# A change to a kernel

A Trainium2 kernel in raw Bass. Each change is traced through the code before it is run; then its result is given, and at the end why.

## The inputs

From the reference program:

~~~python
D_MODEL = 1024
BATCH = 1
SEQ = 256
DEPTH = 2
N_A = DEPTH // 2
N_B = DEPTH - N_A
HEAD_DIM = 64
CHUNK = 128
N_SG = 12
SG_WIDTH = N_SG * HEAD_DIM
DIL_PAIRS = ((128, 1), (512, 4), (2048, 16))
HEADS_PER_DIL = 4
N_DIL_HEADS = HEADS_PER_DIL * len(DIL_PAIRS)
DIL_Q_WIDTH = N_DIL_HEADS * HEAD_DIM
DIL_OUT_WIDTH = HEADS_PER_DIL * HEAD_DIM
N_MEM = 256
MEM_HEADS = 4
MEM_WIDTH = MEM_HEADS * HEAD_DIM
N_EXPERTS = 16
N_EXPERT_GROUPS = 4
EXPERTS_PER_GROUP = N_EXPERTS // N_EXPERT_GROUPS
TOP_K = 2
D_EXPERT = 1024
MOE_BLOCK = 128
ALPHA = (2 * DEPTH) ** 0.25
BETA = (8 * DEPTH) ** -0.25
LN_EPS = 1e-5
ATT_SCALE = 1.0 / math.sqrt(HEAD_DIM)
RET_HEADS = 8
RET_DK = 64
RET_DV = 128
RET_CHUNK = 128
RET_THETA = 10000.0
DSA_HEADS = 8
DSA_DIM = 64
ROT_DIM = DSA_DIM // 4
ROPE_THETA = 500000.0
IDX_HEADS = 4
IDX_DIM = 64
TOPK_MAX = 256
Q_BLOCK = 128
RWKV_HEADS = 8
RWKV_DIM = 64
DECAY_LORA = 64
AAA_LORA = 64
GATE_LORA = 128
RWKV_GN_EPS = 64e-5
D_FF = 2816
RMS_EPS = 1e-6
def setup_inputs(seed=0):
    out = dict(first_inputs(seed))
    for name, value in second_inputs(seed + 1).items():
        if name != "x":
            out[name + "_2"] = value
    return out
def setup_inputs(seed=0):
    import zlib
    import numpy as np
    out = dict(_drawn_inputs(seed))
    spreads = {}
    factors = {'sg_ln_g': 7.659,
     'sg_ln_b': 3.231,
     'norm_ffa_2': 2.7,
     'rwkv_w2_2': 8.0,
     'rwkv_a0_2': 2.848,
     'rwkv_k_k_2': 26.378,
     'rwkv_k_a_2': 5.21,
     'rwkv_ln_w_2': 16.819,
     'rwkv_ln_b_2': 23.986,
     'norm_ffb_2': 4.198,
     'norm_final_2': 22.842}
    for name, (base, spread) in spreads.items():
        noise = np.random.default_rng([zlib.crc32(name.encode()), seed]).standard_normal(out[name].shape)
        drawn = base * np.exp(spread * noise) if base else spread * noise
        out[name] = __import__('jax').numpy.asarray(drawn.astype(out[name].dtype))
    for name, factor in factors.items():
        out[name] = (out[name] * factor).astype(out[name].dtype)
    return out
~~~

## The kernel

This version passes the check below. Parts that the changes do not touch are left out, as marked.

~~~python
from contextlib import ExitStack
import math
import numpy as np
import concourse.bass as bass
from concourse import mybir
F32 = mybir.dt.float32
F32R = mybir.dt.float32r
I32 = mybir.dt.int32
ALU = mybir.AluOpType
ACT = mybir.ActivationFunctionType
AX = mybir.AxisListType
P = 128
D = 1024
KC = D // P
# ... lines 15 to 36 left out
LN_EPS, RMS_EPS, GN_EPS = 1e-5, 1e-6, 64e-5
SCALE = 1.0 / math.sqrt(HD)
NEG = -1e30
PAD_LOW = -3e38
MARK = 3e38
DECAY = math.exp(-0.5)
# ... lines 43 to 49 stand in the diff
DQ, DKV, DKI = 3072, 3584, 3840
RW = 4036
GATE = 5828
RW_CHUNKS = 14
PV_ROWS = {"rwkv_mu": 14, "rwkv_a0": 4, "rwkv_k_k": 4, "rwkv_k_a": 4, "rwkv_r_k": 4,
# ... lines 55 to 60 left out
PV_STEP = P // LAYERS
TURN = {
    "moe0": {
# ... lines 64 to 66 left out
        ("g", "jobs"): 48, ("g", "pieces"): 24, ("g", "half"): 18,
        ("sp", "jobs"): 48,
    },
    "moe1": {
# ... lines 71 to 73 left out
        ("g", "jobs"): 48, ("g", "pieces"): 24, ("g", "half"): 18,
# ... lines 75 to 77 left out
def constants():
# ... lines 79 to 81 left out
    one = {}
    one["ident"] = np.eye(P, dtype=f)
    one["before"] = (s < t).astype(f)
    one["ones"] = np.ones((P, P), f)
    one["zeros"] = np.zeros((P, P), f)
    one["iota"] = np.broadcast_to(np.arange(CAP, dtype=f), (P, CAP))
    one["causal_qp"] = (s <= t).astype(f)
    q = (i[:, None, None] + P * np.arange(T)[None, :, None])
    k = np.arange(SEQ)[None, None, :]
    one["reldist"] = (k - q).astype(f).reshape(P, -1)
    for d in DILATIONS:
        ok = (k <= q) & ((q - k) % d == 0) & ((q - k) // d <= DIL_WINDOW)
        one[f"dil{d}"] = np.where(ok, 0.0, NEG).astype(f).reshape(P, -1)
    two = {}
    two["ident"] = one["ident"]
# ... lines 97 to 104 left out
    while m < CH:
        lv.append(((sc // (2 * m) == tc // (2 * m)) & (sc % (2 * m) < m) & (tc % (2 * m) >= m)).astype(f))
# ... lines 107 to 123 left out
    for part in (one, two):
        at, n, cols = {}, 0, []
        for name, v in part.items():
            at[name] = (n, n + v.shape[1])
            n += v.shape[1]
            cols.append(np.ascontiguousarray(v, f))
        out.append((at, np.ascontiguousarray(np.concatenate(cols, 1))))
    return out
class Counter:
    def __init__(self, semaphore, step=1, start=0):
        self.semaphore, self.step, self.n, self.base = semaphore, step, start, 0
    def value(self, n):
        v = n * self.step
        return v if isinstance(self.base, int) and self.base == 0 else self.base + v
# ... lines 138 to 142 left out
class Ring:
# ... lines 144 to 149 left out
    def value(self, turn, step=1):
        v = turn * step
        return v if isinstance(self.rounds, int) and self.rounds == 0 else self.rounds * step + v
def build(nc, a, out, regions=("A", "moe0", "B", "moe1", "two"), layers_two=LAYERS):
    (c1_at, _), (c2_at, _) = constants()
    NC = max(max(v[1] for v in c1_at.values()), max(v[1] for v in c2_at.values()))
    with ExitStack() as ctx:
# ... lines 157 to 160 left out
        def sb_twice(name, shape):
# ... lines 162 to 164 left out
            return x, nc.alloc_sbuf_tensor_at(name + "_parts", shape, F32R, offset=at)
        ring, ring_parts = sb_twice("weight_ring", [P, SLOTS, 2048])
        X = sb("x_tok", [P, T, D])
        XT, XH = sb_twice("x_chan", [P, KC, SEQ])
        H, H_parts = sb_twice("h_tok", [P, T, D])
        GB = sb("norm_gain_bias", [P, 2, D])
        C = sb("tables", [P, NC + 512])
# ... lines 172 to 174 left out
        def view(at, *shape, of=W):
            size = int(np.prod(shape))
            assert at + size <= ARENA, (at, shape)
            v = of[:, at:at + size]
            if len(shape) == 2:
                v = v.rearrange("p (a b) -> p a b", b=shape[1])
            elif len(shape) == 3:
                v = v.rearrange("p (a b c) -> p a b c", b=shape[1], c=shape[2])
            elif len(shape) == 4:
                v = v.rearrange("p (a b c d) -> p a b c d", b=shape[1], c=shape[2], d=shape[3])
            return v
        class Layout:
            def __init__(self, at=0):
                self.at = at
            def __call__(self, *shape, of=W):
                v = view(self.at, *shape, of=of)
                self.at += int(np.prod(shape))
                return v
        def tab(at, name, *shape):
            lo, hi = at[name]
            v = C[:, lo:hi]
# ... lines 196 to 198 left out
        ident = tab(c1_at, "ident")
# ... lines 200 to 206 left out
        RING_OF = {"A": RAW, "moe0": EXPERT_SLOTS, "B": RAW, "moe1": EXPERT_SLOTS, "two": RAW}
        SEMS = {r: stage_semaphores("_" + r, slots) for r, slots in RING_OF.items()}
        s_full, s_free, s_slot, s_acc_full, s_acc_free, s_used, s_v2p, s_a2p, s_v2a, s_a2v = SEMS["A"]
        def use(semaphores):
            nonlocal s_full, s_free, s_slot, s_acc_full, s_acc_free, s_used, s_v2p, s_a2p, s_v2a, s_a2v
            s_full, s_free, s_slot, s_acc_full, s_acc_free, s_used, s_v2p, s_a2p, s_v2a, s_a2v = semaphores
# ... lines 213 to 219 left out
        s_exp = sem("sparse_exponentials")
# ... lines 221 to 224 left out
        s_spare = [sem(f"spare_rows_loaded{i}") for i in range(SPARES)]
        s_load = {n: sem(f"loaded_{n}") for n in
                  ("norms", "x", "mem", "tables1", "tables2", "ident", "sgw", "router", "brouter", "gb", "rows", "lora", "w0")}
        s_out = sem("stored")
        block = ctx.enter_context(nc.Block())
        class Engine:
# ... lines 231 to 271 left out
            def leave(self, turns):
                steps = TURN[self.tag]
                for k, v in self.all():
# ... lines 275 to 283 left out
                    else:
                        v.base = self.fold(turns, per * v.step, self.old[k]) if per else self.old[k]
            def fold(self, turns, per, old):
                if isinstance(turns, int) and isinstance(old, int):
# ... lines 288 to 293 left out
            def high(self, in_h=False):
# ... lines 295 to 297 left out
                before = self.in_high.get(buf)
                self.in_high[buf] = self.jobs.n
                return buf, before
            def skip(self, k=1):
                self.pieces.n += k
            def take(self):
                return self.pieces.take()[0]
            def filled(self):
                return self.pieces.value((self.pieces.n - 1) // BANKS + 1)
# ... lines 307 to 310 left out
        class Tensor(Engine):
# ... lines 312 to 320 left out
            def transposes(self, blocks):
                b = self.take()
                self.e.wait_ge(s_free[b], self.emptied())
                for lo, src, rows, cols in blocks:
                    last = nc.tensor.transpose(ps[0:cols, b, lo:lo + rows], src, ident[0:rows, 0:rows])
                last.then_inc(s_full[b], 1)
                return b
            def to_channels(self, src, n_chunks, first=0):
                for c in range(first, n_chunks, 2):
                    self.transposes([(j * SEQ + t * P, src[:, t, (c + j) * P:(c + j + 1) * P], P, P)
                                     for j in range(min(2, n_chunks - c)) for t in range(T)])
            def gemm_tok(self, act, kc=KC, n=BLK, col=0, width=None, slot=None, first_inc=None):
                if slot is None:
                    slot = self.job()
                    self.e.wait_ge(s_slot[slot], self.landed())
# ... lines 336 to 338 left out
                w = ring[:, slot, :kc * width].rearrange("p (k n) -> p k n", n=width)
# ... lines 340 to 346 left out
                return slot
            def gemm_chan(self, act, ready=None):
                slot = self.job()
                self.e.wait_ge(s_slot[slot], self.landed())
                b = self.take()
                self.e.wait_ge(s_free[b], self.emptied())
                w = ring[:, slot, :].rearrange("p (k n) -> p k n", n=BLK)
# ... lines 354 to 360 left out
        class Stream(Engine):
            before = None
            def stage(self, name):
                if name != "A":
                    self.before = (s_used, self.jobs)
                super().stage(name)
            def wait_slot(self, held=()):
                if self.jobs.n > self.jobs.size:
                    self.e.wait_ge(s_used, self.in_use())
                elif held:
# ... lines 371 to 375 left out
                    self.e.wait_ge(used, n if isinstance(r, int) and r == 0 else r * old.size + n)
            def load(self, src, n, width):
                s, r = self.jobs.take()
                self.wait_slot(() if self.before is None else (s,))
                self.e.dma_start(ring[:, s, :n * width].rearrange("p (k n) -> p k n", n=width),
                                 src.rearrange("(k p) n -> p k n", p=P)).then_inc(s_slot[s], 16)
            def in_use(self):
                n = self.jobs.n
                r = self.jobs.rounds
                return n if isinstance(r, int) and r == 0 else r * self.jobs.size + n
            def blocks(self, w, lo, hi):
                for c in range(lo, hi, BLK):
                    self.load(w[:, c:min(c + BLK, hi)], KC, min(BLK, hi - c))
            def empty(self, jobs):
                for _ in range(jobs):
                    s, r = self.jobs.take()
                    self.e.wait_ge(s_used, self.in_use())
                    self.e.sem_inc(s_slot[s], 16)
            def pad(self):
                self.empty(-self.jobs.n % self.jobs.size)
        class Relay(Engine):
            def freed(self, jobs=1, pieces=1):
# ... lines 398 to 401 left out
                self.e.sem_inc(s_used, jobs)
            def pad(self):
# ... lines 404 to 406 left out
                if k:
# ... lines 408 to 410 left out
                    self.e.sem_inc(s_used, k)
# ... lines 412 to 428 left out
        def tiny(*shape):
            size = int(np.prod(shape))
            lo = tiny_at[0]
            tiny_at[0] += size
            assert tiny_at[0] <= 1152
            r = small[:, lo:lo + size]
# ... lines 435 to 445 left out
        CAT, CAT_H = view(lay.at, KC, SEQ), lay(KC, SEQ, of=W_parts)
        CAT_L, X_L, MEM_H, MEM_L = (view(lo, KC, SEQ, of=W_parts) for lo in (3584, 5632, 0, 7680))
# ... lines 448 to 452 left out
        lay = Layout(after_mem)
        XG, PM, PG, PGT = lay(KC, P), lay(T, P), lay(T, P), lay(SEQ)
        work = lay.at
        SILU, HG, HT, YD = lay(2, 2 * BLK), lay(D), lay(KC, P), lay(D)
        EXPERT_ROWS = [ring[:, i, :].rearrange("p (k n) -> p k n", n=D) for i in range(SLOTS)] + \
# ... lines 458 to 465 stand in the diff
        SGB = tiny(N_SG)
        NORMS = (("ln1_g", 0), ("ln1_b", 0), ("ln1_g", 1), ("ln1_b", 1), ("ln2_g", 0), ("ln2_b", 0))
        NORM_COLS = tiny(len(NORMS) * KC)
        NORM_ROWS = sb("norm_rows", [len(NORMS) * KC, P])
        TOP2, LOW2, BEST = tiny(T * GROUPS, 2), tiny(T * GROUPS, 2), tiny(T * GROUPS)
# ... lines 471 to 481 left out
        ones_t = tab(c1_at, "ones")
        BUF = {"scores": SBUFF, "ptr": PTR}
        B_X_L, B_CAT_L = view(0, KC, SEQ, of=W_parts), view(11776, 4, SEQ, of=W_parts)
        DIL_P = view(5632, 4, T, SEQ)
        DIL_BIAS = [view(lo, T, SEQ) for lo in (2560, 3072, *range(7680, 9728, 512), *range(18432, 21504, 512))]
        DIL_RATES = view(7680, 3, 2 * SEQ)
# ... lines 488 to 495 left out
        pe, v, s, g, sp = (Tensor(nc.tensor, "pe"), Lanes(nc.vector, "v"), Lanes(nc.scalar, "s"),
                           Relay(nc.gpsimd, "g"), Stream(nc.sync, "sp"))
# ... lines 498 to 500 left out
        def copy_channels(en, mine, dst, n_chunks, gain=None, bias=None):
            for i, c in enumerate(range(0, n_chunks, 2)):
                if i % 2 != mine:
                    en.skip()
                    continue
# ... lines 506 to 508 left out
                for j in range(m):
                    src, o = ps[:, b, j * SEQ:(j + 1) * SEQ], dst[:, c + j, :]
                    if gain is not None:
                        if mine:
                            last = nc.vector.tensor_scalar(o, src, gain[:, c + j:c + j + 1], bias[:, c + j:c + j + 1],
                                                           ALU.mult, ALU.add)
                        else:
                            last = nc.scalar.activation(o, src, ACT.Identity, scale=gain[:, c + j:c + j + 1],
                                                        bias=bias[:, c + j:c + j + 1])
                    elif mine:
                        last = nc.vector.tensor_copy(o, src)
                    else:
                        last = nc.scalar.activation(o, src, ACT.Copy)
                last.then_inc(s_free[b], 1)
        def pe_turn_tokens(src=H, ready=None):
            entry = pe.pieces.n
            banks = [pe.take() for _ in range(KC // 2)]
            for t in range(T):
                pe.e.wait_ge(ready or s_v2p, pe.c["x" if ready else "v2p"].next())
                for i, b in enumerate(banks):
                    if t == 0:
                        pe.e.wait_ge(s_free[b], pe.pieces.value((entry + i) // BANKS + 1))
                    for j in range(2):
                        c = 2 * i + j
                        last = nc.tensor.transpose(ps[:, b, j * SEQ + t * P:j * SEQ + (t + 1) * P],
                                                   src[:, t, c * P:(c + 1) * P], ident)
# ... lines 535 to 550 left out
        def v_scores(heads, probs, bias=None, settle=True):
            for h in heads:
                b = v.take()
                v.e.wait_ge(s_full[b], v.filled())
                if bias is None:
# ... lines 556 to 558 left out
                    continue
# ... lines 560 to 568 left out
            if bias is not None:
# ... lines 570 to 599 left out
        def pe_values(heads, probs, val, out_head, first, final, bank0=4):
            if first:
# ... lines 602 to 604 left out
            for h in heads:
                total[out_head(h)] = total.get(out_head(h), 0) + 1
            def values(h, i, n):
# ... lines 608 to 610 left out
                for jt in range(T):
                    last = pe.mm(at, val(h, jt), BUF["ptr"][:, i % 2, jt, :], start=(jt == 0 and o not in done_in),
                                 stop=(jt == T - 1 and done_in.get(o, 0) == total[o] - 1))
                done_in[o] = done_in.get(o, 0) + 1
                return last
            held = None
            for i, h in enumerate(heads):
# ... lines 618 to 626 left out
        def s_values(heads):
            for i, h in enumerate(heads):
# ... lines 629 to 678 left out
        def s_load_gb(gain, bias, n, wait=True):
            if wait:
                s.e.wait_ge(s_v2a, s.c["v2a"].next())
            for j, x in enumerate((gain, bias) if bias is not None else (gain,)):
                s.e.dma_start(GB[:, j, 0:n], x.partition_broadcast(P)).then_inc(s_load["gb"], 16)
# ... lines 684 to 721 left out
        left = {}
        def v_left(t):
            b, full, count, free = left[t]
            v.e.wait_ge(full, count)
# ... lines 726 to 730 left out
        def v_add_experts(l, between=None):
            for t in range(T):
                v.e.wait_ge(SEMS[f"moe{l}"][3], t + 1)
# ... lines 734 to 801 left out
        def s_a():
            s.e.dma_start(C[:, 0:P], a["tables1"][:, 0:P]).then_inc(s_load["ident"], 16)
            s.e.dma_start(H[:, :, :], a["mem"].rearrange("(t p) n -> p t n", p=P)).then_inc(s_load["mem"], 16)
# ... lines 805 to 839 left out
        def v_a():
# ... lines 841 to 874 left out
            v_norm(UG[:, :, SG:2 * SG], SG, LN_EPS, GB[:, 0, 0:SG], GB[:, 1, 0:SG])[-1].then_inc(s_v2p, 1)
# ... lines 876 to 922 left out
        def sp_a():
# ... lines 924 to 927 left out
            sp.e.dma_start(C[:, P:a["tables1"].shape[1]], a["tables1"][:, P:]).then_inc(s_load["tables1"], 16)
# ... lines 929 to 953 left out
        def pe_turned(probs):
            pe.e.wait_ge(s_exp, pe.c["exp"].next())
# ... lines 956 to 1041 left out
        def s_b():
# ... lines 1043 to 1075 left out
            def exponential(h):
# ... lines 1077 to 1080 left out
                last.then_inc(s_exp, 1)
# ... lines 1082 to 1111 left out
        def v_b():
            v.stage("B")
# ... lines 1114 to 1134 left out
            dist = tab(c1_at, "reldist", SEQ)
            def biases(heads):
                for h in heads:
                    nc.vector.scalar_tensor_tensor(DIL_BIAS[h], dist, slopes[h],
                                                   tab(c1_at, f"dil{DILATIONS[h // DIL_OUT]}", SEQ), ALU.mult, ALU.add)
# ... lines 1140 to 1156 left out
            def softmax_head(h):
                b = v.take()
                v.e.wait_ge(s_full[b], v.filled())
                if h >= 2:
                    v.e.wait_ge(s_exp, v.c["exp"].next())
# ... lines 1162 to 1181 left out
            v.e.wait_ge(s_exp, v.c["exp"].next(2))
# ... lines 1183 to 1230 left out
        def g_b():
            g.stage("B")
# ... lines 1233 to 1248 left out
        def sp_b():
            sp.stage("B")
# ... lines 1251 to 1258 left out
            return en.e.snap(more * (PAIRS // 2) + (PAIRS // 2 - 1))
        def later_pair(en, i):
            return i if isinstance(i, int) else en.e.snap(i & (PAIRS - 1))
        def loops(en, l, steps, body):
            with en.e.Fori(0, steps) as i:
# ... lines 1264 to 1269 stand in the diff
            pe.e.wait_ge(s_load["router"], 16)
            pe.e.wait_ge(s_load["tables1"], 16)
            b = pe.take()
            pe.e.wait_ge(s_free[b], pe.emptied())
            for t in range(T):
# ... lines 1275 to 1281 left out
            zeros = tab(c1_at, "zeros")
# ... lines 1283 to 1288 left out
            before = tab(c1_at, "before")
# ... lines 1290 to 1292 left out
            pe.mm(ps[:, b, 32:48], ones_t, E01[:, 0, :], start=True, stop=False)
            pe.mm(ps[:, b, 32:48], ones_t, E01[:, 1, :], start=False, stop=True).then_inc(s_full[b], 1)
            def pair_rows(x, k):
                return x.rearrange("p (j q k) -> p j k q", q=P, k=2)[:, k // 2, k % 2, :]
            def two_pieces():
                opened = [pe.take() for _ in range(2)]
# ... lines 1299 to 1320 stand in the diff
                if j < 3:
                    last.then_inc(s_half, 1)
            def gather(i):
                b = pe.take()
                pe.e.wait_ge(s_free[b], pe.emptied())
                for kk in range(4):
                    for t in range(T):
                        last = pe.mm(ps[:, b, kk * P:(kk + 1) * P], pair_rows(X[:, t, :], i * 4 + kk), PM[:, t, :],
# ... lines 1329 to 1333 left out
            def begin(gathered):
                read(gathered[0])
                gate = two_pieces()
                step(0, gate, XG)
                return gate, gathered[1]
            def rest(begun, first=False):
                gate, second_half = begun
                up = two_pieces()
                step(0, up, XG)
# ... lines 1343 to 1349 stand in the diff
                pe.e.wait_ge(s_v2p, pe.c["v2p"].next())
                gathered = [] if last else [gather(0)]
                turned = []
                for i in range(2):
                    read(up_piece + i)
                    pe.transposes([(jj * P, pair_rows(HG, i * 4 + jj), P, P) for jj in range(4)])
                    turned.append(pe.pieces.n - 1)
                if not last:
                    gathered.append(gather(1))
                for t in range(T):
                    pe.transposes([(0, PG[:, t, :], P, P)])
                for piece in turned:
                    read(piece)
# ... lines 1363 to 1369 stand in the diff
                def scatter(t, half):
                    return pe.mm(ps[:, 4 + 2 * t + half, :], PGT[:, t * P:(t + 1) * P],
                                 YD[:, half * 512:(half + 1) * 512], start=False, stop=last, skip_group_check=True)
                if last:
                    for half in range(2):
                        read(down_piece + half)
                    for t in range(T):
                        scatter(t, 0)
                        scatter(t, 1).then_inc(s_acc_full, 1)
                else:
                    for half in range(2):
                        read(down_piece + half)
                        for t in range(T):
                            scatter(t, half)
                return gate
            pe.e.wait_ge(s_v2p, pe.c["v2p"].next())
            rest(begin([gather(0), gather(1)]), True)
            rest(down(first=True))
            def body(i):
                for _ in range(2):
                    rest(down())
            loops(pe, l, later_pairs(pe), body)
            down(last=True)
        def s_moe(l):
# ... lines 1394 to 1405 left out
            def pair(last):
                s.other_jobs(24)
                for half in range(2):
                    b = s.take()
                    s.e.wait_ge(s_full[b], s.filled())
                    nc.scalar.activation(SILU[:, half, :], ps[:, b, :], ACT.Silu).then_inc(s_free[b], 1)
                s.skip(2)
                if not last:
                    evict(flat(XG[:, 0:4, :]))
                evict(flat(HT[:, 0:4, :]))
                s.skip(1 if last else 2)
                for t in range(T):
                    evict(PGT[:, t * P:(t + 1) * P])
                evict(YD[:, 0:512])
                s.skip()
# ... lines 1421 to 1426 stand in the diff
                    pair(False)
            loops(s, l, later_pairs(s), body)
            pair(True)
        def v_moe(l):
            v.stage(f"moe{l}")
# ... lines 1432 to 1517 left out
            iota = tab(c1_at, "iota")
            def places(pr):
                cols = bass.ds(pr * 2, 2)
# ... lines 1521 to 1539 left out
            def pair(i, last):
# ... lines 1541 to 1548 left out
                for half in range(2):
                    b = v.take()
                    v.e.wait_ge(s_full[b], v.filled())
                    gate = v.pieces.n - 3
                    v.e.wait_ge(s_free[gate % BANKS], v.read_out(gate))
                    nc.vector.tensor_tensor(HG[:, half * 512:(half + 1) * 512], SILU[:, half, :], ps[:, b, :],
                                            ALU.mult).then_inc(s_free[b], 1)
                v.skip(1 if last else 2)
                evict(flat(HT[:, 4:8, :]))
                if not last:
                    evict(flat(XG[:, 4:8, :]))
# ... lines 1560 to 1569 left out
            evict(flat(XG[:, 4:8, :]))
            pair(0, False)
            def body(i):
                for k in range(2):
                    pair(i * 2 + (1 + k), False)
            loops(v, l, later_pairs(v), body)
            pair(PAIRS - 1, True)
# ... lines 1577 to 1592 stand in the diff
                g.freed(2, 2)
                g.freed(2, 2)
# ... lines 1595 to 1601 stand in the diff
                    down()
                    gate_and_up()
            loops(g, l, later_pairs(g), body)
            down(last=True)
        def sp_moe(l):
            sp.stage(f"moe{l}")
            used, old = sp.before
            def rows_of_expert(w, e, j, pr):
                src = a[w][l, bass.ds(pr * 2 + e, 1), j * 2 * P:(j + 1) * 2 * P, :]
                sp.e.lower_val(src.offset * 4)
                return src.rearrange("o (p k) n -> p (o k) n", p=P)
            def one(w, e, j, pr):
                sl, r = sp.jobs.take()
                src = rows_of_expert(w, e, j, pr)
                sp.wait_slot()
                sp.e.dma_start(EXPERT_ROWS[sl], src).then_inc(s_slot[sl], 16)
            def gate_and_up(pr):
                for j in range(4):
                    for w in ("w_gate", "w_up"):
                        for e in range(2):
                            one(w, e, j, pr)
            def down(pr, first=0):
                for j in range(first, 4):
# ... lines 1625 to 1654 stand in the diff
                sp.enter(f"moe{l}", (i, 1))
                for k in range(2):
                    down(later_pair(sp, i * 2 + (1 + k)))
                    gate_and_up(later_pair(sp, i * 2 + (2 + k)))
            sp.leave(steps)
            down(PAIRS - 1)
# ... lines 1661 to 1665 left out
        LORA, G2 = GB[:, 1, 0:512], GB[:, 1, 512:1024]
        W0B = C[:, NC:NC + 512]
# ... lines 1668 to 1671 left out
        AH, AL, XL = (lay(n, SEQ, of=W_parts) for n in (D_FF // P, D_FF // P, KC))
# ... lines 1673 to 1679 left out
        RQKT, RTMP = lay(T, D), lay(4, T, 4, 32)
        RVT, RGT, QKT, STM, RO = lay(T, D), lay(T, D), lay(KC, SEQ), lay(4, 384), lay(T, D)
        YTL = view(8704, KC, SEQ, of=W_parts)
        XLM = lay(KC, SEQ, of=W_parts)
        DT, DTMP, DTV = lay(T, D), lay(4, T, 16, 8), lay(T, HD)
        lay = Layout(branch)
        DCT = lay(KC, SEQ)
        IS, RL, WORKD, MASK = lay(T, SEQ), lay(T, SEQ), lay(T, SEQ), lay(T, SEQ)
        DPRB, DSB, DPTR = lay(DH, T, SEQ), lay(2, T, SEQ), lay(4, T, SEQ)
        TOP8, RCP_TOK = tiny(T, 8), tiny(T, DH)
        RATES = view(branch + KC * SEQ, 2, SEQ)
        lay = Layout()
        WR_, WK_, LR, WA, KKN, LWT, PI, IPI = (lay(4, SEQ), lay(4, SEQ), lay(2, SEQ), lay(4, SEQ), lay(4, SEQ),
                                               lay(T, 512), lay(4, SEQ), lay(4, SEQ))
        MT = view(0, 2 * WH, 4 * CH)
# ... lines 1695 to 1698 left out
        TOK = [lay(T, 512), view(5632, T, 512), view(6656, T, 512)]
# ... lines 1700 to 1704 left out
        YTS, MTMPS = YO, view(7680, T, BLK)
        GATES_S = [view(lo, T, BLK) for lo in (15360, 15872, 4608, 5120)]
        YOH, YOL = view(11264, 4, SEQ, of=W_parts), view(12288, 4, SEQ, of=W_parts)
        GATES_W = view(4096, T, D)
        AM, YM = view(4096, 2 * WH, CH), view(14336, 2 * WH, CH)
        XM = BK[:, 0].rearrange("p a b -> p (a b)").rearrange("p (i n) -> p i n", n=CH)
        lo = 8192 + (1 + 1 + 1 + 2 + 2 + 3) * 1024
        XTM = view(lo, 2 * WH, CH)
        def pv(name, n=None):
            lo = PV_AT[name]
            return PV[:, lo:lo + PV_ROWS[name]]
        def v_rms(between=None):
            for t in range(T):
# ... lines 1718 to 1720 left out
                nc.vector.tensor_scalar(H[:, t, :], X[:, t, :], RSTD[:, t:t + 1], None, ALU.mult).then_inc(s_v2p, 1)
                if t == 0 and between is not None:
                    between()
        def s_rate(t):
            s.e.wait_ge(s_x, s.c["x"].next())
            nc.scalar.activation(H[:, t, :], X[:, t, :], ACT.Square, accum_out=SS[:, t:t + 1])
            s.sync()
            nc.scalar.activation(RSTD[:, t:t + 1], SS[:, t:t + 1], ACT.Sqrt, bias=EPS[:, :],
                                 scale=1.0 / D).then_inc(s_root_known, 1)
# ... lines 1730 to 1734 left out
        def s_part_high(in_h=False):
# ... lines 1736 to 1738 left out
            if before:
                s.e.wait_ge(s_used, RAW + before)
# ... lines 1741 to 1752 left out
        def s_ahead(*loads):
            for m in loads:
                s_part_high()
                s.other_jobs(whole_after.get(m, 0))
        def v_ahead(*loads):
            for m in loads:
                v_part_low()
                v.other_jobs(whole_after.get(m, 0))
# ... lines 1761 to 1764 left out
        def pe_tok(act, entry=None, first_inc=None, late=None):
# ... lines 1766 to 1768 left out
            for t in range(T):
                for k in range(KC):
                    if entry is not None and t == 0:
                        chunk_ready(entry, k)
                    if late is not None and t == 0 and k == KC - 2:
# ... lines 1774 to 1787 left out
        def pe_chan(act, entry=None):
# ... lines 1789 to 1791 left out
            for j in range(2):
                for k in range(KC):
                    if entry is not None and j == 0:
# ... lines 1795 to 1798 left out
        def s_high(dst, gain, n_chunks=KC, first=0):
            for c in range(first, n_chunks, 2):
                b = s.take()
                s.e.wait_ge(s_full[b], s.filled())
                for j in range(2):
                    last = nc.scalar.activation(dst[:, c + j, :], ps[:, b, j * SEQ:(j + 1) * SEQ], ACT.Copy,
                                                scale=1.0 if gain is None else gain[:, c + j:c + j + 1])
                last.then_inc(s_a2v, 1)
        def v_low(dst, high, gain, n_chunks=KC, first=0):
            for c in range(first, n_chunks, 2):
                b = v.take()
                v.e.wait_ge(s_a2v, v.c["a2v"].next())
                for j in range(2):
                    if gain is not None:
# ... lines 1813 to 1815 left out
                if gain is None:
# ... lines 1817 to 1821 left out
        def pe_ffn():
# ... lines 1823 to 1836 left out
            def down(i):
                w = part(D)
                pe.e.wait_ge(s_v2p, pe.c["v2p"].next())
                final = i == FF_STEPS - 1
                for t, j in [(t, j) for t in range(T) for j in range(2)] if final else \
                        [(t, j) for j in range(2) for t in range(T)]:
                    c = 2 * i + j
                    h = [x[:, c, t * P:(t + 1) * P] for x in (AH, AL)]
                    for half in range(2):
                        last = products(ps[:, 4 + 2 * t + half, :], h,
                                        [x[:, j, half * 512:(half + 1) * 512] for x in w],
                                        c == 0, c == D_FF // P - 1)
                    if final and j == 1:
                        last.then_inc(s_acc_full, 1)
                if not final:
                    last.then_inc(s_aj, 1)
# ... lines 1853 to 1899 left out
        def v_ffn(gain, ahead=None):
# ... lines 1901 to 1903 left out
            for i in range(FF_STEPS):
# ... lines 1905 to 1926 left out
                hi, lo = AH[:, 2 * i:2 * i + 2, :], AL[:, 2 * i:2 * i + 2, :]
                nc.vector.tensor_copy(hi, FTMP[:, :, :])
                v.sync()
                nc.vector.tensor_tensor(lo, FTMP[:, :, :], f32(hi), ALU.subtract).then_inc(s_v2p, 1)
# ... lines 1931 to 1939 left out
        def g_ffn():
            g.skip(4)
            for i in range(FF_STEPS):
                g.freed(2, 2 if i else 3)
                if i:
                    g.e.wait_ge(s_aj, g.c["aj"].next())
                    g.jobs.n += 1
                    g.e.sem_inc(s_used, 1)
            g.e.wait_ge(s_acc_full, g.c["acc"].next(T))
            g.jobs.n += 1
            g.e.sem_inc(s_used, 1)
# ... lines 1951 to 1966 left out
        def s_load_rows():
            at = 0
            for name, n in PV_ROWS.items():
                for l in range(LAYERS):
                    lo = l * PV_STEP + at
                    s.e.dma_start(ROWS[lo:lo + n, :], a[name + "_2"][l:l + 1, :].rearrange("o (c p) -> (o c) p", p=P))\
                        .then_inc(s_load["rows"], 16)
                at += n
        def pe_params():
            pe.e.wait_ge(s_load["rows"], 16 * LAYERS * len(PV_ROWS))
# ... lines 1977 to 2003 left out
        def v_merge_retention(n):
# ... lines 2005 to 2008 left out
            nc.vector.tensor_tensor(H[:, :, gate_cols(n)], GATEB[:, n % 2], heads2(b), ALU.mult).then_inc(s_free[b], 1)
# ... lines 2010 to 2014 left out
        def pe_merge_sparse(n):
            pe_tok((XH, XLM))
            sparse_slot[0] = pe.gemm_tok(YTS, kc=4, col=(n % 2) * BLK, width=2 * BLK,
                                         slot=sparse_slot[0] if n % 2 else None)
# ... lines 2019 to 2062 left out
        def v_merge_rwkv():
            v.e.wait_ge(s_a2v, v.c["a2v"].next())
            v.e.sem_inc(s_acc_free, 1)
# ... lines 2066 to 2072 left out
        def g_merge_rwkv():
            for _ in range(4):
                g.e.wait_ge(s_gates, g.c["gates"].next())
                g.jobs.n += 1
                g.e.sem_inc(s_used, 1)
# ... lines 2078 to 2271 left out
        def s_sparse():
# ... lines 2273 to 2277 left out
            def exponential(h):
# ... lines 2279 to 2282 left out
                last.then_inc(s_exp, 1)
# ... lines 2284 to 2295 left out
        def v_sparse():
# ... lines 2297 to 2313 left out
            src = IS
            for i in range(TOPK // 8):
# ... lines 2316 to 2321 left out
                src = WORKD
# ... lines 2323 to 2331 left out
            def softmax_head(h):
                b = v.take()
                v.e.wait_ge(s_full[b], v.filled())
                if h >= 2:
                    v.e.wait_ge(s_exp, v.c["exp"].next())
# ... lines 2337 to 2353 left out
            v.e.wait_ge(s_exp, v.c["exp"].next(2))
# ... lines 2355 to 2375 left out
        def pe_headsum(src, n_chunks=4):
            pe.e.wait_ge(s_v2p, pe.c["v2p"].next())
            for c in range(0, n_chunks, 2):
                b = pe.take()
                pe.e.wait_ge(s_free[b], pe.emptied())
                pe.mm(ps[:, b, :], head_sum, flat(src[:, c:c + 2, :]), start=True, stop=True).then_inc(s_full[b], 1)
# ... lines 2382 to 2401 left out
        def v_rates_of_tokens(first, second, op1, op2):
            b = v.take()
            v.e.wait_ge(s_full[b], v.filled())
            nc.vector.tensor_scalar(flat(RSS[:, :, :]), ps[:, b, 0:T * RH], first, second, op1, op2).then_inc(s_free[b], 1)
# ... lines 2406 to 2690 left out
        def v_rwkv():
# ... lines 2692 to 2728 left out
            for c in range(0, 4, 2):
                b = v.take()
                v.e.wait_ge(s_full[b], v.filled())
                kk = flat(KKN[:, c:c + 2])
                nc.vector.tensor_tensor(kk, kk, ps[:, b, :], ALU.mult).then_inc(s_free[b], 1)
# ... lines 2734 to 2901 left out
        def s_two():
# ... lines 2903 to 2905 left out
            for l in range(layers_two):
# ... lines 2907 to 2909 left out
                if l == 0:
                    s.e.dma_start(C[:, P:a["tables2"].shape[1]], a["tables2"][:, P:]).then_inc(s_load["tables2"], 16)
                    s.e.dma_start(GB[:, 0, :], a["norm_final_2"].partition_broadcast(P)).then_inc(s_load["gb"], 16)
# ... lines 2913 to 3016 left out
        def _(e):
            for stage in RING_OF:
                use(SEMS[stage])
                for b in range(BANKS):
                    e.sem_inc(s_free[b], 1)
                e.sem_inc(s_acc_free, 1)
# ... lines 3023 to 3030 left out
        def _(e):
            for stage, slots in RING_OF.items():
                use(SEMS[stage])
                e.sem_inc(s_used, slots)
# ... lines 3035 to 3054 left out
    (_, tables1), (_, tables2) = constants()
# ... lines 3056 to 3073 left out
~~~

## The check

Each version is built for the chip and then run in the instruction-level simulator with its race detector on. The run must end, and the outputs must be finite and agree with the reference within bounds. A version can fail by a data race, a semaphore race, a deadlock, NaN or inf, wrong values, a read of memory that it has not written, or a refusal by the build. The simulator fills memory that was never written with NaN and refuses most reads of bytes that still belong to an earlier tile.

## Change 1, to the kernel above

~~~diff
--- before.py
+++ after.py
@@ -43,7 +43,7 @@
 SLOTS = 8
 RAW, HIGHS = 5, 3
 EXPERT_SLOTS = 16
-SPARES = 4
+SPARES = 6
 BANKS = 4
 BLK = 256
 RQ, RK, RV, RG = 0, 512, 1024, 2048
@@ -458,8 +458,14 @@
             [view(at, 2, D) for at in (13568, 15616, 17664, 19712, 0, 8960, 11008)] + \
             [XT.rearrange("p c n -> p (c n)").rearrange("p (k n) -> p k n", n=D)]
         table_end = max(hi for _, hi in c1_at.values())
-        SPARE_ROWS = [view(work, 2, D), view(work + 2 * D, 2, D),
-                      C[:, table_end:table_end + 2 * D].rearrange("p (k n) -> p k n", n=D), GB[:, :, :]]
+        def column_halves(x):
+            return x if isinstance(x, tuple) else [x[:, :, half * 512:(half + 1) * 512] for half in range(2)]
+        def of_table(lo):
+            return C[:, lo:lo + 2 * D].rearrange("p (k n) -> p k n", n=D)
+        def spare_rows(l):
+            fifth = H[:, :, :] if l else (H[:, :, 512:1024], view(work + 4 * D, 2, 512))
+            return [view(work, 2, D), view(work + 2 * D, 2, D), of_table(table_end), GB[:, :, :],
+                    fifth, of_table(c1_at["causal_qp"][0])]
         LSUM, MX, NMX, RCP = (tiny(DIL_HEADS, T) for _ in range(4))
         ST, MVAR, RSTD = tiny(T, 12, 6)[:, :, 0:4, :], tiny(T, 2), tiny(T)
         EPS, LNEPS, READY = tiny(1), tiny(1), tiny(1)
@@ -1264,6 +1270,10 @@
                 en.enter(f"moe{l}", (i, 1))
                 body(i)
             en.leave(steps)
+        def down_spares(l, j):
+            return {2: (None if l == 0 else 5, 4), 3: (2, 3)}.get(j, (None, None))
+        def spare_loaded(l, i):
+            return {4: (32, 48)[l], 5: 16}.get(i, 16 * (l + 1))
         def pe_moe(l):
             pe.stage(f"moe{l}")
             entry = pe_turn_tokens(X)
@@ -1299,22 +1309,22 @@
                 for b in opened:
                     pe.e.wait_ge(s_free[b], pe.emptied())
                 return opened
-            def step(j, opened, act, spare=None):
+            def step(j, opened, act, spares=(None, None)):
                 rows = []
-                for e in range(2):
+                for spare in spares:
                     if spare is None:
                         slot = pe.job()
                         pe.e.wait_ge(s_slot[slot], pe.landed())
-                        rows.append(EXPERT_ROWS[slot])
+                        rows.append(column_halves(EXPERT_ROWS[slot]))
                     else:
-                        pe.e.wait_ge(s_spare[spare + e], 16 * (l + 1))
-                        rows.append(SPARE_ROWS[spare + e])
+                        pe.e.wait_ge(s_spare[spare], spare_loaded(l, spare))
+                        rows.append(column_halves(spare_rows(l)[spare]))
                 for kk in range(2):
                     for half in range(2):
                         for e in range(2):
                             last = pe.mm(ps[e * CAP:(e + 1) * CAP, opened[half], :],
                                          act[:, 2 * j + kk, e * CAP:(e + 1) * CAP],
-                                         rows[e][:, kk, half * 512:(half + 1) * 512],
+                                         rows[e][half][:, kk, :],
                                          start=(j == 0 and kk == 0), stop=(j == 3 and kk == 1))
                         if j == 3 and kk == 1:
                             last.then_inc(s_full[opened[half]], 1)
@@ -1343,7 +1353,7 @@
                 for j in range(1, 4):
                     if j == 2:
                         read(second_half)
-                    step(j, gate, XG, 0 if first and j == 3 else None)
+                    step(j, gate, XG, (0, 1) if first and j == 3 else (None, None))
                     step(j, up, XG)
             def down(last=False, first=False):
                 up_piece = pe.pieces.n - 2
@@ -1363,7 +1373,7 @@
                 opened = two_pieces()
                 down_piece = pe.pieces.n - 2
                 for j in range(4):
-                    step(j, opened, HT, 2 if first and j == 0 else None)
+                    step(j, opened, HT, down_spares(l, j) if first else (None, None))
                 gate = None if last else begin(gathered)
                 for t in range(T):
                     read(down_piece - 2 + t)
@@ -1421,6 +1431,7 @@
             evict(flat(XG[:, 0:4, :]))
             s.skip()
             pair(False)
+            s.e.wait_ge(s_full[(s.pieces.n - 1) % BANKS], s.filled())
             s_load_gb(a["ln2_g"][l], a["ln2_b"][l], D, wait=False)
             def body(i):
                 for _ in range(2):
@@ -1577,16 +1588,15 @@
         def g_moe(l):
             g.stage(f"moe{l}")
             g.skip(6 + 2)
-            def steps_done(n, spare=0):
-                for i in range(n):
+            def steps_done(n, ring_jobs=2):
+                for _ in range(n):
                     g.e.wait_ge(s_half, g.c["half"].next())
-                    if i < spare:
-                        continue
-                    g.jobs.n += 2
-                    g.e.sem_inc(s_used, 2)
-            def down(last=False, spare=0):
+                    g.jobs.n += ring_jobs
+                    if ring_jobs:
+                        g.e.sem_inc(s_used, ring_jobs)
+            def down(last=False):
                 g.skip(4 if last else 6)
-                steps_done(3, spare)
+                steps_done(3)
                 g.freed(2, 2)
             def gate_and_up():
                 steps_done(6)
@@ -1595,7 +1605,10 @@
             steps_done(6)
             g.skip(2)
             g.freed(2, 2)
-            down(spare=1)
+            g.skip(6)
+            steps_done(2)
+            steps_done(1, down_spares(l, 2).count(None))
+            g.skip(2)
             gate_and_up()
             def body(i):
                 for _ in range(2):
@@ -1625,30 +1638,46 @@
                     for e in range(2):
                         one("w_down", e, j, pr)
             def spare(i, w, e, j):
-                sp.e.dma_start(SPARE_ROWS[i], rows_of_expert(w, e, j, 0)).then_inc(s_spare[i], 16)
+                sp.e.dma_start(spare_rows(l)[i], rows_of_expert(w, e, j, 0)).then_inc(s_spare[i], 16)
+            def spare_half(i, half, w, e, j):
+                src = rows_of_expert(w, e, j, 0)[:, :, half * 512:(half + 1) * 512]
+                sp.e.dma_start(spare_rows(l)[i][half], src).then_inc(s_spare[i], 16)
             turn = [(w, e, j) for j in range(3) for w in ("w_gate", "w_up") for e in range(2)] + \
-                [("w_up", e, 3) for e in range(2)] + [("w_down", e, 1) for e in range(2)]
+                [("w_up", e, 3) for e in range(2)] + [("w_down", e, 0) for e in range(2)]
             for _ in turn:
                 sp.jobs.take()
             def first_turn(sl):
                 sp.e.dma_start(EXPERT_ROWS[sl], rows_of_expert(*turn[sl], 0)).then_inc(s_slot[sl], 16)
-            spare(2, "w_down", 0, 0)
+            spare(2, "w_down", 0, 3)
+            if l == 0:
+                spare_half(4, 0, "w_down", 1, 2)
+            else:
+                sp.e.wait_ge(s_exp, 1)
+                spare(5, "w_down", 0, 2)
             sp.e.wait_ge(s_room, l + 1)
             for sl in range(SLOTS, SLOTS + 4):
                 first_turn(sl)
+            if l == 1:
+                sp.e.wait_ge(SEMS["B"][3], 2)
+                spare(4, "w_down", 1, 2)
             for sl in range(SLOTS):
                 sp.wait_slot((sl,))
                 first_turn(sl)
             sp.e.wait_ge(used, old.size + old.n)
             spare(0, "w_gate", 0, 3)
             spare(1, "w_gate", 1, 3)
+            if l == 0:
+                spare_half(4, 1, "w_down", 1, 2)
             for sl in range(SLOTS + 4, EXPERT_SLOTS - 1):
                 first_turn(sl)
             sp.e.wait_ge(s_gained, l + 1)
-            spare(3, "w_down", 1, 0)
+            spare(3, "w_down", 1, 3)
             sp.e.wait_ge(s_routed, l + 1)
             first_turn(EXPERT_SLOTS - 1)
-            down(0, 2)
+            for j in (1, 2):
+                for e, i in enumerate(down_spares(l, j)):
+                    if i is None:
+                        one("w_down", e, j, 0)
             gate_and_up(1)
             steps = later_pairs(sp)
             with sp.e.Fori(0, steps) as i:
~~~

### Trace

1. Hunks in order.
- `SPARES = 6`: two more `s_spare` semaphores.
- `spare_rows(l)`: a fifth buffer (H for l=1; H[:, :, 512:1024] plus 1024 columns of W at `work + 4 * D` for l=0) and a sixth (2048 columns of C from `causal_qp`). `column_halves` splits rows.
- `down_spares`, `spare_loaded`: which buffer serves which step, and wait values.
- `step`: per-expert choice of ring job or spare.
- `rest`, `down`: gate j=3 keeps spares 0 and 1; spares now serve down j=2 and 3 instead of j=0.
- `s_moe`: one wait on `s_full` before the GB reload.
- `g_moe`: new accounting for the first down.
- `sp_moe`: new turn list, new loads, waits on `s_exp` and `SEMS["B"][3]`.

2. Do PE and sp agree on ring content? `turn` has 12 gate/up entries for j=0..2, two `w_up` j=3 and two `w_down` j=0: 16. PE consumes gate j0 (slots 0,1), up j0 (2,3), gate j1 (4,5), up j1 (6,7), j2 (8..11), gate j3 from spares, up j3 (12,13), down j0 (14,15). Down j=1 takes jobs 17 and 18, which `for j in (1, 2)` loads through `one`. Down j=2 gives l=0 `(None, 4)`: one ring job, e=0, loaded as job 19. For l=1 it gives `(5, 4)`: no ring job. Down j=3 is `(2, 3)`. Sources: spare 2 is `w_down, 0, 3`, spare 3 `w_down, 1, 3`, spare 4 `w_down, 1, 2`, spare 5 `w_down, 0, 2`. All match their step and expert.

3. Spare semaphore values. Spare 4 in moe0 gets two DMAs on one semaphore, 32 in all, and PE waits for 32. A partial mix cannot reach 32 before both land. In moe1 one more DMA gives 48, as `(32, 48)[l]` says. Spare 5 is loaded once: 16. Spares 0 to 3 get 16 per stage. Every wait requires the full sum of everything issued so far, so the Trainium skill's caution about DMAs sharing a semaphore (DMA: Bandwidth & Descriptors) is satisfied.

4. Relay counts. `steps_done(6)` releases 12 jobs and `freed(2, 2)` two, giving 14. Then `g.skip(6)`, `steps_done(2)` gives 4 (down j0, j1), and `steps_done(1, count)` gives 1 for l=0, 0 for l=1. The totals are 19 and 18. PE consumed 14+2+2+1=19 and 18. `s_half` is incremented for j<3 of each phase: six gate/up and three down, and g waits 6+3. Pieces: 6 skipped, then 2 for down where `freed` once counted them. No ring job belongs to j=3, so `skip(2)` releases nothing owed.

5. Can the odd 19 stall the ring? Job 17 waits `s_used` ≥ 17; it starts at 16 and moves by 2 after the first step. Later, waits for n are met by the prefix count of freed jobs, which may jump past n. Job 20 onward is loaded up to 16 ahead, so PE never needs a slot whose release requires the same step. A loop turn is 48 jobs, three times round 16 slots, so any starting offset repeats. After the last trip come the final down's 8 ring jobs: with one pass over the expert pairs, 19 + 7*24 = 187 = 192 - 5 spares; moe1 has 186. How `wait_slot` derives a held slot's last job for the next stage is left out; its visible form `r * old.size + n` does not ask for even numbers.

6. GB reload. Spare 3 is GB and PE now reads it in down j=3, half 1 included. In `pair(False)` ACT evicts YD half 0 and then `s.skip()`s half 1. YD half 0's `s_full` comes before the half 1, kk=1 matmuls, so by itself it would not cover the read. The added `s.e.wait_ge(s_full[(s.pieces.n - 1) % BANKS], s.filled())` names the skipped piece; its increment hangs on the last matmul of the step (kk=1, half=1, e=1). TensorE matmuls complete in program order, as the TensorE page states, so GB is free at the DMA. For all other spares, overwriting follows similarly: SILU and HT/YD are written only after gate pieces are full, after spares 0 and 1 were read at gate j=3.

7. Shapes. `rows[e][half][:, kk, :]` is [128, 512] from a [P,2,512] view; the tuple for l=0 has H[:, :, 512:1024] with T=2 and `view(work + 4 * D, 2, 512)`, both [P,2,512]. The half source `[:, :, half*512:...]` is [P,2,512] too. The matmul output is 512 fp32, one bank. All legal.

8. Does the sixth buffer spill over live tables? From `causal_qp`: 128 + reldist 512 + three dil tables 1536 = 2176 columns, and 2048 are used. ident, before, ones, zeros and iota come earlier in `one`, so routing in moe1 keeps its tables. The end lies under `table_end`, so spare 2 is not touched. Stage moe0 does not load it, since `down_spares(0, 2)` has None.

9. Are the dil tables finished with when `sp.e.wait_ge(s_exp, 1)` passes? Readers are the `scalar_tensor_tensor` calls in `biases` on VectorE in B. `s_exp` is incremented by ACT's `exponential(h)`, which follows VectorE work of softmax head 0. `DIL_BIAS` has 2+4+6=12 separate buffers, one per head, so all can be built ahead. `biases` is defined before `softmax_head`. The calls themselves are left out; printed lines show no bias built after head 0. No printed line of A increments `s_exp`.

10. H in moe1: the load waits `SEMS["B"][3]` ≥ 2, the accumulator-full semaphore of B. The B increments are left out. sp has by then issued all of B's loads, so PE can proceed without sp and no cycle appears. Whether any B access of H follows is not printed.

11. H[:, :, 512:1024] in moe0 is loaded at stage start with no wait of its own. The known early use is `mem`, transposed by PE; sp's last loads in A waited on `s_used` (ring of RAW=5), behind that PE work. Other A uses of columns 512 and above are left out. The second half is loaded after `used` reaches `old.size + old.n`, like spares 0 and 1, which ends PE's reads of A operands such as MEM_L.

12. Does `work + 5 * D` run into an expert slot? The slots in W cover 0..2048 and 8960 upward. XG, PM, PG, PGT take 1024+256+256+256=1792. With MEM_H ending at 2048 as the likely start, `work` is 3840 and the spare ends at 3840+5120=8960, exactly the next slot. `after_mem` itself is left out. `view` asserts the arena bound.

13. Next-stage safety: H and W are rewritten after `v_add_experts` waits the moe accumulators, which follow the first down on PE.

14. Weighing: no printed line yields a fault. The riskiest access is the GB reload against spare 3, closed by the added `s_full` wait; next are the loads into H and the dil tables, guarded by `s_exp` and `SEMS["B"][3]`, with some users out of sight. The forecast is a pass, with a data race on H or the tables as the residual risk.

Verdict before the run: it passes the check (chance of passing: 70 in 100).

### Result

The version passed the check. It also gave the right result on a Trainium2 chip.

## Why change 1 passed

A near version failed with a data race:

~~~text
RaceCondition: Single-core race (core 0)
WRITE(norm_gain_bias) without proper synchronization with prior op READ(norm_gain_bias) which is PE instruction #1001, but this WRITE is only synchronized with PE instructions through #999. The current op is SDMA packets on HWDGE queue of Activation (qActDynamicHW) engines 0,1,2,3,4,5,6,7,8,9,10,11,12,13,14,15 (#28 on engine 0).
[cut]
~~~

From that version to this one (the hunks that bear on the fault; 3 others are left out):

~~~diff
--- before.py
+++ after.py
@@ -1433,4 +1432,5 @@
             s.skip()
             pair(False)
+            s.e.wait_ge(s_full[(s.pieces.n - 1) % BANKS], s.filled())
             s_load_gb(a["ln2_g"][l], a["ln2_b"][l], D, wait=False)
             def body(i):
~~~

The likeliest break was the reload of `GB`. The change moves spare 3, which is `GB`, from down j=0 to down j=3, the last step before the result pieces are full.

In `step` the order is kk, half, e. The first piece's `last.then_inc(s_full[opened[half]], 1)` is followed by two more matmuls (kk=1, half=1, e=0 and 1), and the one with e=1 reads `GB`. In `pair`, ACT waits for the first piece to evict `YD[:, 0:512]`, then only skips the second. Without another wait, `s_load_gb(..., wait=False)` can write `GB` too early. The added `s.e.wait_ge(s_full[(s.pieces.n - 1) % BANKS], s.filled())` waits for the skipped piece, whose increment sits on that last matmul. The increment is on the engine instruction, so it fires on completion (the PSUM page).

The near version lacks this line. Its message names the pair: a DMA of the Activation queue writes `norm_gain_bias` after a read by PE #1001, synchronized only through #999. That gap of two likely is those two matmuls, #999 being the last of half 0. The three other differing hunks are not printed, so their effect cannot be judged here. Before the change `GB` was read at j=0, so the wait for the first piece covered it.

The trace in hindsight. The forecast was right. Step 6 decided it: it found the skipped piece, the two later matmuls and the added wait. One claim there is false: "SILU and HT/YD are written only after gate pieces are full". ACT writes `SILU[:, half, :]` after its own piece, so SILU half 0 can be written while the second gate piece still reads spare 0. That is safe because this read is at `work` + 1536 to 2048, inside HG, and SILU ends at `work` + 1024. The other counts hold: 19 and 18 jobs, 187 and 186 in all with one pass over the expert pairs, 2176 table columns, 12 bias buffers. Steps 5, 9, 10, 11 and 12 leaned on left-out lines or a guess (`after_mem` at 2048). The pass shows no race was found on H, the tables or W; it does not prove their unseen ordering.

To carry over. When an operand buffer moves to the last step of an accumulation, check that whoever reloads it waits for the piece whose increment follows the buffer's last read, not for an earlier piece of the same group.
